# A change to a kernel

A Trainium2 kernel in Tile. Each change is traced through the code before it is run; then its result is given, and at the end why.

## The inputs

From the reference program:

~~~python
D_MODEL = 1024
BATCH = 1
SEQ = 512
DEPTH = 2
N_A_LAYERS = DEPTH // 2
N_B_LAYERS = DEPTH - N_A_LAYERS
CONV_WIDTH = 3
D_FF = 2816
N_HEADS = 8
QK_NOPE_DIM = 128
QK_ROPE_DIM = 64
V_HEAD_DIM = 128
Q_LORA_RANK = 512
KV_LORA_RANK = 256
ROPE_THETA = 10000.0
RMS_EPS = 1e-6
Q_BLOCK = 128
kernel_name = "yoco_shortconv_mla_convffn_trunk"
_drawn_inputs = setup_inputs
def setup_inputs(seed: int = 0) -> dict:
    key = jax.random.key(seed)
    ks = jax.random.split(key, 24)
    f32 = jnp.float32
    def w(k, shape, fan_in):
        return jax.random.normal(k, shape, f32) * (fan_in ** -0.5)
    def gain(k, shape):
        return 1.0 + 0.02 * jax.random.normal(k, shape, f32)
    return {
        "x": jax.random.normal(ks[0], (BATCH, SEQ, D_MODEL), f32),
        "a_mix_norm": gain(ks[1], (N_A_LAYERS, D_MODEL)),
        "a_w_in": w(ks[2], (N_A_LAYERS, D_MODEL, 3 * D_MODEL), D_MODEL),
        "a_conv": w(ks[3], (N_A_LAYERS, CONV_WIDTH, D_MODEL), CONV_WIDTH),
        "a_w_out": w(ks[4], (N_A_LAYERS, D_MODEL, D_MODEL), D_MODEL),
        "b_mix_norm": gain(ks[5], (N_B_LAYERS, D_MODEL)),
        "b_w_dq": w(ks[6], (N_B_LAYERS, D_MODEL, Q_LORA_RANK), D_MODEL),
        "b_q_norm": gain(ks[7], (N_B_LAYERS, Q_LORA_RANK)),
        "b_w_uq": w(ks[8], (N_B_LAYERS, Q_LORA_RANK, N_HEADS * (QK_NOPE_DIM + QK_ROPE_DIM)), Q_LORA_RANK),
        "b_w_o": w(ks[9], (N_B_LAYERS, N_HEADS * V_HEAD_DIM, D_MODEL), N_HEADS * V_HEAD_DIM),
        "kv_in_norm": gain(ks[10], (D_MODEL,)),
        "w_dkv": w(ks[11], (D_MODEL, KV_LORA_RANK + QK_ROPE_DIM), D_MODEL),
        "kv_norm": gain(ks[12], (KV_LORA_RANK,)),
        "w_ukv": w(ks[13], (KV_LORA_RANK, N_HEADS * (QK_NOPE_DIM + V_HEAD_DIM)), KV_LORA_RANK),
        "ffn_norm": gain(ks[14], (DEPTH, D_MODEL)),
        "ffn_w_up": w(ks[15], (DEPTH, D_MODEL, 2 * D_FF), D_MODEL),
        "ffn_conv": w(ks[16], (DEPTH, CONV_WIDTH, 2 * D_FF), CONV_WIDTH),
        "ffn_w_down": w(ks[17], (DEPTH, D_FF, D_MODEL), D_FF),
        "final_norm": gain(ks[18], (D_MODEL,)),
    }
def setup_inputs(seed=0):
    import zlib
    import numpy as np
    out = dict(_drawn_inputs(seed))
    spreads = {}
    factors = {'b_mix_norm': 8.0,
     'b_q_norm': 8.0,
     'kv_in_norm': 8.0,
     'kv_norm': 8.0,
     'ffn_norm': 3.442,
     'final_norm': 2.9}
    for name, (base, spread) in spreads.items():
        noise = np.random.default_rng([zlib.crc32(name.encode()), seed]).standard_normal(out[name].shape)
        drawn = base * np.exp(spread * noise) if base else spread * noise
        out[name] = __import__('jax').numpy.asarray(drawn.astype(out[name].dtype))
    for name, factor in factors.items():
        out[name] = (out[name] * factor).astype(out[name].dtype)
    return out
~~~

## The kernel

This version passes the check below. Parts that the changes do not touch are left out, as marked.

~~~python
from contextlib import ExitStack
import numpy as np
import concourse.bass as bass
import concourse.tile as tile
from concourse import mybir
from concourse.masks import make_identity
from concourse._compat import with_exitstack
F32 = mybir.dt.float32
F32R = mybir.dt.float32r
AF = mybir.ActivationFunctionType
ALU = mybir.AluOpType
AX = mybir.AxisListType
P = 128
T = 512
D = 1024
KD = D // P
DFF = 2816
NFF = DFF // P
FFN = [("p", 0), ("p", 1), ("p", 2), ("p", 3), ("Q", 4), ("Q", 6), ("D", 0, 0, 2), ("p", 8), ("Q", 9), ("Q", 11),
       ("p", 13), ("Q", 14), ("D", 1, 0, 2), ("Q", 16), ("p", 18), ("Q", 19), ("D", 2, 0, 1), ("p", 21),
       ("D", 2, 1, 2), ("D", 3, 0, 2)]
PARTS = [(0, 6), (6, 14), (14, 18), (18, 22)]
HID = 8
POOL = {"W11", "W12", "S1", "W22", "S3"}
NH = 8
EPS = 1e-6
SCALE = 192 ** -0.5
CB = 8
NEG = -3.0e38
G_MIX, G_FFN, G_KV, G_B, G_Q, G_C = 0, 8, 24, 32, 40, 44
C_A = 46
C_F = C_A + 24
NV = C_F + 2 * 3 * 2 * NFF
ORDER = [("v", 0), ("v", 1), ("r", 0), ("p", 0), ("r", 1), ("p", 1)]
for _h in range(NH):
# ... lines 36 to 43 left out
    ORDER += {3: [("w", 0, 0, 4)], 4: [("w", 0, 4, 8)], 5: [("w", 1, 0, 4)], 6: [("w", 2, 0, 4)],
              7: [("w", 2, 6, 8)]}.get(_h, [])
ORDER += [("a", 7), ("w", 3, 0, 8)]
def slots():
    out, open_ = [], None
    for what, *a in FFN:
        if what == "Q":
            out.append(("P1", a[0]))
            if open_ is not None:
                out += [("P4", open_), ("P3", open_), ("P6", a[0]), ("P2", a[0]), ("P5", a[0]), ("P7", a[0])]
            else:
                out += [("P2", a[0]), ("P6", a[0]), ("P5", a[0]), ("P7", a[0])]
            open_ = a[0]
        else:
            out.append((what, *a))
            if open_ is not None:
                out += [("P4", open_), ("P3", open_)]
                open_ = None
    return out
PROD = {"P1": ("W11", "B", True, 0), "P2": ("W12", "A", True, 2), "P6": ("S2", "B", False, 6),
        "P5": ("S1", "C", True, 4), "P7": ("S3", "B", False, 5), "P4": ("W22", "B", False, 7),
        "P3": ("S4", "C", False, 3)}
class Plan:
    def __init__(self):
        self.kinds, self.loads, self.part, self.open, self.j = [], [], [], 0, None
    def plain(self, blocks):
        for b in blocks:
            self.part.append(b)
            if len(self.part) == CB:
                self.kinds.append(("plain", []))
                self.loads.append(self.part)
                self.part = []
    def cols(self, name, m, ks):
        self.plain((name, k, m) for k in ks)
    def prod(self, p, name, j):
        assert not self.part
        kind = PROD[p][0]
        new = {"W11": ["11", "21"] + ["22"] * (not self.open), "W12": ["12"],
               "W22": ["22"] * (self.open > 1)}.get(kind, [])
        self.open += {"W11": 1, "S4": -1}.get(kind, 0)
        self.kinds.append((kind, new))
        j = {"W22": self.j}.get(kind, j)
        self.j = j
        for r in new:
            row, half = int(r[0]) - 1, int(r[1]) - 1
            self.loads.append([(name, 2 * i + half, row * NFF + j + s) for s in range(2) for i in range(KD // 2)])
def plan():
# ... lines 91 to 97 left out
    for m in range(KD):
        p.cols("wout", m, range(KD))
    def ffn(layer):
        for what, j, *h in slots():
            if what == "p":
                p.cols(f"up{layer}", j, range(KD))
                p.cols(f"up{layer}", NFF + j, range(KD))
            elif what == "D":
                for half in range(*h):
                    if layer == 0:
                        for m in range(4 * half, 4 * half + 4):
                            p.cols("dn0", m, range(*PARTS[j]))
                    else:
                        for k in range(*PARTS[j]):
                            p.plain(("dn1", k, 4 * half + c) for c in range(4))
            else:
                p.prod(what, f"up{layer}", j)
    ffn(0)
    for k in range(KD):
        p.plain(("wd", k, m) for m in range(3))
# ... lines 118 to 133 left out
    assert not p.part
    return p
class Weights:
    def __init__(self, nc, pool, src, prefetch):
        self.nc, self.pool, self.src = nc, pool, src
        self.kinds = plan().kinds
        self.n = len(self.kinds)
        self.raw, self.ready, self.done, self.pos, self.prefetch = 0, [], 0, 0, prefetch
        self.first, self.groups, self.extra = [], [], None
    def tile(self, tag, d, pool=None, bufs=3):
        return (pool or self.pool).tile([P, CB * P], d, tag=tag, name=f"{tag}{self.raw}_{len(self.ready)}", bufs=bufs)
    def load(self, t, a=0, z=CB):
        s = slice(a * P, z * P)
        self.nc.sync.dma_start(t[:, s], self.src[self.raw][:, s])
        if z == CB:
            self.raw += 1
        return t
    def raw_tile(self):
        return self.tile("wraw", F32)
    def spare(self, role):
        return self.tile("x" + role, F32, self.extra, 1)
    def split(self, raw, a=0, z=CB, engine=None):
        if a == 0:
            self.ready.append((self.tile("whi", F32R), self.tile("wlo", F32R)))
        hi, lo = (t[:, a * P:z * P] for t in self.ready[-1])
        raw = raw[:, a * P:z * P]
        self.nc.scalar.activation(hi, raw, AF.Copy)
        (engine or self.nc.vector).tensor_tensor(lo, raw, hi, op=ALU.subtract)
    def prepare(self):
        c = len(self.ready)
        (kind, new), V, G = self.kinds[c], self.nc.vector, self.nc.gpsimd
        e = G if kind in POOL or c in POOL else V
        if kind == "W11":
            self.groups.append({})
        g = self.groups[0 if kind in ("W22", "S4") else -1] if self.groups else None
        if kind != "W22":
            for r in new:
                g[r] = self.load(self.raw_tile() if r == "11" else self.spare(r))
        if kind == "plain":
            raw = self.first.pop(0) if self.first else self.load(self.raw_tile())
        elif kind == "S2":
            g["s3"], g["s2"] = self.spare("s3"), self.spare("s2")
            V.tensor_tensor(g["s3"], g["11"], g["21"], op=ALU.add)
            V.tensor_tensor(g["s2"], g["s3"], g["22"], op=ALU.add)
            raw = g["s2"]
        elif kind == "S1":
            raw = g["21"]
            self.sum(raw, g["22"])
        elif kind == "S3":
            raw = g["s3"]
        elif kind == "S4":
            raw = g["s2"]
            self.sum(raw, g["12"])
            self.groups.pop(0)
        else:
            raw = g[kind[1:]]
        self.split(raw, engine=e)
        if kind == "W22":
            for r in new:
                self.groups[-1][r] = self.load(self.spare(r))
    def sum(self, a, b):
        self.nc.vector.tensor_tensor(a, a, b, op=ALU.add)
    def ahead(self):
        while len(self.ready) < min(self.n, self.done + 1 + self.prefetch):
            self.prepare()
    def take(self, n=1):
        o = self.pos
        assert o + n <= CB and self.kinds[self.done][0] == "plain"
        self.ahead()
        hi, lo = self.ready[self.done]
        self.pos += n
        if self.pos == CB:
            self.pos, self.done = 0, self.done + 1
        return hi[:, o * P:(o + n) * P], lo[:, o * P:(o + n) * P]
    def chunk(self, kind):
        assert self.pos == 0 and self.kinds[self.done][0] == kind
        self.ahead()
        self.done += 1
        return self.ready[self.done - 1]
@with_exitstack
def trunk(ctx: ExitStack, tc: tile.TileContext, xT, wst, pvec, tabs, sign, gfin, out):
    nc = tc.nc
    V, S, G, PE = nc.vector, nc.scalar, nc.gpsimd, nc.tensor
    def open_(name, side):
        p = tc.tile_pool(name=name, bufs=1, side=side, reuse_waits="tile")
        return p, p.__enter__()
    def close(p):
        p[0].__exit__(None, None, None)
    cp = ctx.enter_context(tc.tile_pool(name="cp", bufs=1, side="left"))
    wp = ctx.enter_context(tc.tile_pool(name="wp", bufs=1, side="left"))
    ap_ = ctx.enter_context(tc.tile_pool(name="ap", bufs=1, side="left"))
    pp = ctx.enter_context(tc.tile_pool(name="pp", bufs=4, space=bass.MemoryType.PSUM))
    uid = [0]
    def nm(s):
        uid[0] += 1
        return f"{s}_{uid[0]}"
    turn_ = [0]
    def bank(tag=None):
        if tag is None:
            turn_[0] ^= 1
            tag = f"p{turn_[0]}"
        return pp.tile([P, T], F32, tag=tag, name=nm("ps"), bufs=4)
    W = Weights(nc, wp, wst, 2)
    pv = cp.tile([P, NV], F32, name="pv")
    G.dma_start(pv[:, :G_FFN], pvec[:, :G_FFN])
    ident = cp.tile([P, P], F32, name="ident")
    make_identity(nc, ident)
    ones_f = cp.tile([P, P], F32, name="ones_f")
    nc.gpsimd.memset(ones_f, 1.0)
    ones = cp.tile([P, P], F32R, name="ones")
    V.tensor_copy(ones, ones_f)
    S.activation(ones_f, ones_f, AF.Copy)
    def col(c):
        return pv[:, c:c + 1]
    def mm3(ps, w, a, start, stop):
        (wh, wl), (ah, al) = w, a
        PE.matmul(ps, wh, ah, start=start, stop=False)
        PE.matmul(ps, wh, al, start=False, stop=False)
        PE.matmul(ps, wl, ah, start=False, stop=stop)
    def gemm(slabs, mid=None, tag=None):
        ps = bank(tag)
        n = len(slabs)
        for i, a in enumerate(slabs):
            if mid and i == n // 2:
                mid()
            mm3(ps, W.take(), a, i == 0, i == n - 1)
        return ps
    def pair(pool, tag, bufs):
        return (pool.tile([P, T], F32R, tag=tag + "H", name=nm(tag + "H"), bufs=bufs),
                pool.tile([P, T], F32R, tag=tag + "L", name=nm(tag + "L"), bufs=bufs))
    def split(pool, tag, bufs, src, gain=None):
        hi, lo = pair(pool, tag, bufs)
        if gain is None:
            S.activation(hi, src, AF.Copy)
            V.tensor_tensor(lo, src, hi, op=ALU.subtract)
        else:
            S.activation(hi, src, AF.Copy, scale=gain)
            V.scalar_tensor_tensor(lo, src, gain, hi, op0=ALU.mult, op1=ALU.subtract)
        return hi, lo
    class Norm:
        def __init__(self):
            self.acc = ap_.tile([P, T], F32, tag="acc", name=nm("acc"), bufs=1)
            self.n = 0
        def add(self, src):
            if self.n == 0:
                S.activation(self.acc, src, AF.Square)
            else:
                sq = ap_.tile([P, T], F32, tag="sq", name=nm("sq"), bufs=2)
                S.activation(sq, src, AF.Square)
                V.tensor_tensor(self.acc, self.acc, sq, op=ALU.add)
            self.n += 1
        def sums(self, tag=None):
            hi, lo = (ap_.tile([P, T], F32R, tag="sq", name=nm("na"), bufs=2) for _ in range(2))
            S.activation(hi, self.acc, AF.Copy)
            V.tensor_tensor(lo, self.acc, hi, op=ALU.subtract)
            ps = bank(tag)
            PE.matmul(ps, ones, hi, start=True, stop=False)
            PE.matmul(ps, ones, lo, start=False, stop=True)
            c = ap_.tile([P, 16], F32, tag="nc", name=nm("nc"), bufs=2)
            d = ap_.tile([P, T], F32, tag="sq", name=nm("nd"), bufs=2)
            for b in range(4):
                bs = slice(b * P, b * P + P)
                V.tensor_tensor_reduce(out=d[:, bs], in0=ps[:, bs], in1=ident, scale=1.0, scalar=0.0,
                                       op0=ALU.mult, op1=ALU.add, accum_out=c[:, b:b + 1])
            v, t, r, e = (c[:, 4 * i:4 * i + 4] for i in range(4))
            V.tensor_scalar(v, v, 1.0 / (self.n * P), EPS, op0=ALU.mult, op1=ALU.add)
            S.activation(t, v, AF.Sqrt)
            V.reciprocal(r, t)
            V.tensor_tensor(t, v, r, op=ALU.mult)
            V.tensor_tensor(t, t, r, op=ALU.mult)
            V.tensor_scalar(t, t, -0.5, 1.5, op0=ALU.mult, op1=ALU.add)
            V.tensor_tensor(r, r, t, op=ALU.mult)
            rh = ap_.tile([P, 4], F32R, tag="nh", name=nm("nh"), bufs=2)
            S.activation(rh, r, AF.Copy)
            V.tensor_tensor(e, r, rh, op=ALU.subtract)
            self.d, self.r = [], ap_.tile([P, T], F32, tag="rstd", name=nm("rstd"), bufs=2)
            for x in (rh.bitcast(F32), e):
                d = ap_.tile([P, T], F32R, tag="sq", name=nm("nd"), bufs=2)
                for b in range(4):
                    V.tensor_scalar(d[:, b * P:b * P + P], ident, x[:, b:b + 1], None, op0=ALU.mult)
                self.d.append(d)
        def spread(self, tag=None):
            ps = bank(tag)
            for i, d in enumerate(self.d):
                PE.matmul(ps, ones, d, start=i == 0, stop=i == 1)
            S.activation(self.r, ps, AF.Copy)
    def conv(pool, tag, src, c, step, bufs=2):
        o = pool.tile([P, T], F32, tag=tag, name=nm(tag), bufs=bufs)
        S.activation(o, src, AF.Copy, scale=col(c + 2 * step))
        V.scalar_tensor_tensor(o[:, 1:], src[:, :T - 1], col(c + step), o[:, 1:], op0=ALU.mult, op1=ALU.add)
        V.scalar_tensor_tensor(o[:, 2:], src[:, :T - 2], col(c), o[:, 2:], op0=ALU.mult, op1=ALU.add)
        return o
    def scaled(pool, tag, ps, r, bufs=2):
        o = pool.tile([P, T], F32, tag=tag, name=nm(tag), bufs=bufs)
        V.tensor_tensor(o, ps, r, op=ALU.mult)
        return o
    def start_x(xp):
        return [tuple(xp.tile([P, 8 * 256], F32R, tag="x" + t, name=nm("x" + t), bufs=KD // 2) for t in "HL")
                for _ in range(KD // 2)]
    def slab(x, k, c):
        hi, lo = (t[:, (k % 2) * T:(k % 2) * T + T] for t in x[k // 2])
        S.activation(hi, h[k], AF.Copy, scale=col(c + k))
        V.scalar_tensor_tensor(lo, h[k], col(c + k), hi, op0=ALU.mult, op1=ALU.subtract)
        return hi, lo
    def ffn(fp, layer, x, rstd, down, between=None):
        c0, q = G_FFN + layer * KD, 256
        hid, pend, acc, first = {}, [], {}, []
        hg = [tuple(t[:, (k % 2) * T:(k % 2) * T + T] for t in x[k // 2]) for k in range(KD)]
        def work(n):
            for _ in range(min(n, len(pend))):
                pend.pop(0)()
        def sums(i):
            v, w = (fp.tile([P, 4 * q], F32, tag="xs", name=nm("xs"), bufs=3) for _ in range(2))
            for k in (2 * i, 2 * i + 1):
                S.activation(v[:, (k % 2) * T:(k % 2) * T + T], h[k], AF.Copy, scale=col(c0 + k))
            x11, x12, x21, x22 = (v[:, b * q:b * q + q] for b in range(4))
            t1, t3, n2, t4 = (w[:, b * q:b * q + q] for b in range(4))
            V.tensor_tensor(t1, x11, x12, op=ALU.subtract)
            V.tensor_tensor(t3, x22, x12, op=ALU.subtract)
            V.scalar_tensor_tensor(n2, t1, -1.0, x22, op0=ALU.mult, op1=ALU.subtract)
            V.scalar_tensor_tensor(t4, n2, -1.0, x21, op0=ALU.mult, op1=ALU.subtract)
            hi, lo = (t[:, 4 * q:] for t in x[i])
            S.activation(hi, w, AF.Copy)
            V.tensor_tensor(lo, w, hi, op=ALU.subtract)
        def tail(j, g, u):
            def conv1(src, n):
                c = C_F + layer * 6 * NFF + n * NFF + j
                o = bank("p1")
                S.activation(o, src, AF.Copy, scale=col(c + 4 * NFF))
                V.scalar_tensor_tensor(o[:, 1:], src[:, :T - 1], col(c + 2 * NFF), o[:, 1:], op0=ALU.mult, op1=ALU.add)
                V.scalar_tensor_tensor(o[:, 2:], src[:, :T - 2], col(c), o[:, 2:], op0=ALU.mult, op1=ALU.add)
                return o
            def one():
                sg = fp.tile([P, T], F32, tag="sg", name=nm("sg"), bufs=1)
                S.activation(sg, conv1(g, 0), AF.Silu)
                cell.append(sg)
            def two():
                o = conv1(u, 1)
                V.tensor_tensor(o, o, cell[0], op=ALU.mult)
                hid[j] = split(fp, "hid", HID, o)
            cell = []
            pend.extend([one, two])
        def pair(j, pss):
            xs = fp.tile([P, 2, T], F32, tag="xs", name=nm("xs"), bufs=3)
            for n in range(2):
                V.tensor_tensor(xs[:, n], pss[n], rstd[0], op=ALU.mult)
            tail(j, xs[:, 0], xs[:, 1])
# ... lines 381 to 393 left out
        def after(p, j):
            a = acc[j]
            def keep(tag):
                a[tag] = fp.tile([P, T], F32, tag=tag, name=nm(tag), bufs=2 if tag == "kb" else 1)
                S.activation(a[tag], a["B"], AF.Copy)
            def out(n, half, src, sign):
                o = a["x"][n][:, :, half * q:half * q + q]
                r = rstd[0]
                r = bass.AP(r.tensor, r.offset + half * q, [r.ap[0], [0, 2], [1, q]])
                src = src.rearrange("p (s t) -> p s t", s=2)
                if sign > 0:
                    V.tensor_tensor(o, src, r, op=ALU.mult)
                else:
                    V.scalar_tensor_tensor(o, src, -1.0, r, op0=ALU.mult, op1=ALU.mult)
            def add(b, tag):
                t = fp.tile([P, T], F32, tag="ct", name=nm("ct"), bufs=1)
                V.tensor_tensor(t, a[b], a[tag], op=ALU.add)
                return t
            if p == "P1":
                keep("ka")
            elif p == "P6":
                keep("kb")
            elif p == "P2":
                a["x"] = [fp.tile([P, 2, T], F32, tag="xs", name=nm("xs"), bufs=3) for _ in range(2)]
                out(0, 0, add("A", "ka"), 1)
            elif p == "P7":
                keep("kc")
                out(1, 1, add("C", "kc"), -1)
            elif p == "P4":
                out(1, 0, a["B"], -1)
            elif p == "P3":
                out(0, 1, add("C", "kb"), 1)
                for s in range(2):
                    tail(j + s, a["x"][0][:, s], a["x"][1][:, s])
        for what, j, *hs in slots():
            if what == "p":
                mid = (lambda: norm.sums("p0")) if rstd[0] is None and first else None
                pss = [gemm(hg, mid, "p1")]
                work(1)
                pss.append(gemm(hg, None, "p1"))
                if rstd[0] is None and not first:
                    first.append((j, pss))
                    continue
                if mid:
                    norm.spread("p0")
                    rstd[0] = norm.r
                    pair(*first[0])
                    pend.extend(lambda i=i: sums(i) for i in range(KD // 2))
                pair(j, pss)
                if between and j in (2, 3):
                    pend.append(lambda n=j - 2: between(n))
                work(2)
            elif what == "D":
                for half in range(*hs):
                    for _ in down(j, half, hid):
                        work(1)
            else:
                product(what, j)
                after(what, j)
                work(1)
        work(len(pend))
    h, hg = [], []
    norm = Norm()
    hp = open_("hg0", "left")
    def load_x(n):
        for _ in range(n):
            t = ap_.tile([P, T], F32, tag="h", name=nm("h"), bufs=KD)
            nc.sync.dma_start(t, xT[len(h)])
            h.append(t)
    def split_x(n):
        for _ in range(n):
            hg.append(split(hp[1], "hg", KD, h[len(hg)], col(G_MIX + len(hg))))
# ... lines 466 to 485 left out
    split_x(2)
    W.split(w0[2])
    split_x(3)
    fpp = open_("f0", "right")
    fp = fpp[1]
    rstd = None
    ys = []
    def mix(m, pc, ph, pb):
        cn = scaled(fp, "gn0", pc, rstd)
        hn = scaled(fp, "gn1", ph, rstd)
        V.tensor_tensor(cn, cn, hn, op=ALU.mult)
        cc = conv(fp, "gc0", cn, C_A + m, KD)
        bn = scaled(fp, "gc1", pb, rstd)
        V.tensor_tensor(bn, bn, cc, op=ALU.mult)
        ys.append(split(fp, "hid", KD, bn))
    for m in range(KD):
# ... lines 502 to 510 left out
        pss = [(gemm(hg, norm.sums if m == 1 else None), gemm(hg), gemm(hg))]
        if m == 1:
            norm.spread()
            rstd = norm.r
            pss.insert(0, first)
        for i, (pc, ph, pb) in enumerate(pss, m + 1 - len(pss)):
            mix(i, pc, ph, pb)
    close(hp)
    xp = open_("x0", "left")
    W.extra = xp[1]
    norm, x = Norm(), start_x(xp[1])
    for m in range(KD):
        ps = gemm(ys)
        V.tensor_tensor(h[m], ps, h[m], op=ALU.add)
        slab(x, m, G_FFN)
        norm.add(h[m])
    close(fpp)
    fpp = open_("f1", "right")
    hp, hg = [], []
    def down0(part, half, hid):
        nonlocal norm
        if part == 3 and half == 0:
            close(xp)
            hp.append(open_("hg1", "left"))
            norm = Norm()
        for m in range(4 * half, 4 * half + 4):
            ps = gemm([hid[j] for j in range(*PARTS[part])])
            V.tensor_tensor(h[m], ps, h[m], op=ALU.add)
            if part == 3:
                hg.append(split(hp[0][1], "hg", KD, h[m], col(G_KV + m)))
                norm.add(h[m])
            yield
    ffn(fpp[1], 0, x, [None], down0)
    close(fpp)
    hp = hp[0]
    ao = open_("ao", "right")
    aa = open_("at", "right")
    at = aa[1]
    if True:
        mask = at.tile([P, T], F32, name="mask")
        ct = at.tile([P, 2, T], F32, name="ct")
        sg = at.tile([P, 1], F32, name="sg")
# ... lines 553 to 567 left out
        hg = hb
        cn, norm = [], Norm()
# ... lines 570 to 573 left out
        ks = at.tile([P, T], F32, tag="tm", name="ks", bufs=5)
# ... lines 575 to 593 left out
        vs, kro = {}, []
        def values(half):
            wv = [W.take(4) for _ in range(2)]
            for tb in range(4):
# ... lines 598 to 613 left out
        def rope(half):
            pa, pb = gemm(ql), gemm(ql, None if half else normq.spread)
            a, b = (scaled(at, "tm", ps, normq.r, 5) for ps in (pa, pb))
            t, u = (at.tile([P, T], F32, tag="tm", name=nm("rp"), bufs=5) for _ in range(2))
# ... lines 618 to 624 left out
            for i in range(4):
                q = at.tile([P, T], F32R, tag="qr", name=nm("qr"), bufs=NH)
# ... lines 627 to 629 left out
        qk, es, pts, os_, sums = {}, {}, {}, {}, {}
# ... lines 631 to 635 left out
        def scores(hd):
            kn, qn = qk.pop(hd)
            for i in range(4):
# ... lines 639 to 646 left out
                e = at.tile([P, n], F32, tag=f"e{i}", name=nm("e"), bufs=1)
                st = at.tile([P, 4], F32, tag="st", name=nm("st"), bufs=4)
# ... lines 649 to 655 left out
        def turn(hd):
            pts[hd] = pt = [at.tile([P, 1664], F32R, tag=f"pt{i}", name=nm("pt"), bufs=1) for i in range(2)]
# ... lines 658 to 676 left out
        norm = Norm()
# ... lines 678 to 693 left out
    fpp = open_("f2", "right")
    fp = fpp[1]
    if True:
        fin, r = [], {}
        ss = [ap_.tile([P, 8], F32, name=f"ss{tb}") for tb in range(4)]
        def residual(half):
            tp = [bank() for _ in range(4)]
            for tb in range(4):
                for k in range(4):
                    PE.transpose(tp[tb][:, k * P:k * P + P], h[4 * half + k][:, tb * P:tb * P + P], ident)
            for tb in range(4):
                r[tb, half] = ap_.tile([P, T], F32, tag="h", name=nm("r"), bufs=KD)
                S.activation(r[tb, half], tp[tb], AF.Copy)
        def store(tb):
            for i in range(2):
                x, c, gf = r[tb, i], ss[tb][:, 7:8], fin[0]
                if i == 0 or tb == 2:
                    S.activation(x, x, AF.Copy, scale=c)
                else:
                    V.scalar_tensor_tensor(x, x, c, gf[:, T:], op0=ALU.mult, op1=ALU.mult)
                nc.sync.dma_start(out[tb * P:tb * P + P, i * T:i * T + T], x)
        def down1(part, half, hid):
            ks = list(range(*PARTS[part]))
            n, end = len(ks), part == len(PARTS) - 1
            if end and half == 0:
                close(xp)
                fin.extend([open_("fin", "left")])
                fin.insert(0, fin[0][1].tile([P, D], F32, name="gf"))
                nc.sync.dma_start(fin[0], gfin.partition_broadcast(P))
            gf, last = fin[0] if fin else None, end and half == 1
            ws = [None] * n
            cuts = [[(0, T)]] * 4
            if last:
                cuts = cuts[:3] + [[(0, T // 2), (T // 2, T)]]
            ps = [[bank() for _ in c] for c in cuts]
            def step(tb, k, i):
                a, z = cuts[tb][i]
                (wh, wl), (ah, al) = (x[:, a:z] for x in ws[k]), (x[:, tb * P:tb * P + P] for x in hid[ks[k]])
                o = ps[tb][i][:, :z - a]
                PE.matmul(o, ah, wh, start=k == 0, stop=False)
                PE.matmul(o, ah, wl, start=False, stop=False)
                PE.matmul(o, al, wh, start=False, stop=k == n - 1)
            nk = 0 if last else n
            for k in range(nk):
                ws[k] = W.take(4)
                for tb in range(4):
                    for i in range(len(cuts[tb])):
                        step(tb, k, i)
                yield
            for k in range(nk, n):
                ws[k] = W.take(4)
            for tb in range(4):
                x, c = r[tb, half], [ss[tb][:, i:i + 1] for i in range(8)]
                for i, (a, z) in enumerate(cuts[tb]):
                    for k in range(nk, n):
                        step(tb, k, i)
                    V.tensor_tensor(x[:, a:z], ps[tb][i][:, :z - a], x[:, a:z], op=ALU.add)
                    if end:
                        sq = ap_.tile([P, T], F32, tag="sq", name=nm("sq"), bufs=2)
                        if len(cuts[tb]) == 1:
                            S.activation(sq[:, a:z], x[:, a:z], AF.Square, accum_out=c[half + i])
                        else:
                            V.tensor_tensor_reduce(out=sq[:, a:z], in0=x[:, a:z], in1=x[:, a:z], scale=1.0,
                                                   scalar=0.0, op0=ALU.mult, op1=ALU.add, accum_out=c[half + i])
                if end and half == 0:
                    V.tensor_tensor(x, x, gf[:, :T], op=ALU.mult)
                    V.tensor_scalar(c[3], c[0], 1.0 / D, EPS, op0=ALU.mult, op1=ALU.add)
                if last:
                    for i in range(len(cuts[tb])):
                        V.scalar_tensor_tensor(c[3], c[1 + i], 1.0 / D, c[3], op0=ALU.mult, op1=ALU.add)
                    S.activation(c[4], c[3], AF.Sqrt)
                    V.reciprocal(c[5], c[4])
                    V.scalar_tensor_tensor(c[6], c[5], c[5], c[3], op0=ALU.mult, op1=ALU.mult)
                    V.tensor_scalar(c[6], c[6], -0.5, 1.5, op0=ALU.mult, op1=ALU.add)
                    V.tensor_tensor(c[7], c[5], c[6], op=ALU.mult)
                    if tb == 2:
                        G.tensor_tensor(x, x, gf[:, T:], op=ALU.mult)
                    store(tb)
            yield
        ffn(fp, 1, x, [None], down1, residual)
    close(fpp)
    close(fin[1])
    assert W.done == W.n
def _blocks(w):
    k, m = w.shape
    return w.reshape(k // P, P, m // P, P).transpose(0, 2, 1, 3)
# ... lines 780 to 792 left out
    loads = plan().loads
# ... lines 794 to 799 left out
    def c(v):
        return np.asarray(v).reshape(-1, P).T
# ... lines 802 to 805 left out
def _tables():
# ... lines 807 to 812 left out
    return np.stack([np.tile(c, (4, 1)), np.tile(s, (4, 1)), mask]).astype(f)
def kernel(**inputs):
# ... lines 815 to 826 left out
    args = [nc.dram_tensor(k, a.shape, F32, kind="ExternalInput").ap() for k, a in arrays.items()]
    args.append(nc.dram_tensor("out", (T, D), F32, kind="ExternalOutput").ap())
# ... lines 829 to 833 left out
~~~

## The check

Each version is built for the chip and then run in the instruction-level simulator with its race detector on. The run must end, and the outputs must be finite and agree with the reference within bounds. A version can fail by a data race, a semaphore race, a deadlock, NaN or inf, wrong values, a read of memory that it has not written, or a refusal by the build. The simulator fills memory that was never written with NaN and refuses most reads of bytes that still belong to an earlier tile. Tile gives a tile its slot at its first write; tiles of one tag take their slots in the order in which the code first writes them, while other ready work may be reordered; a deadlock over slots is found when the kernel is built. The race detector takes semaphore waits and drains, with what follows from them, as order. Queue order serves between TensorE's matmuls and transposes, except in the row-tile case below; on another engine it does not order a compute instruction's write after an earlier compute instruction's read, whatever the distance. It also counts as data races, when nothing orders them, two engines on one PSUM bank and 32-partition quadrant, reads included; two matmuls from different row tiles of one tiling mode into one bank and quadrant; and two Pool instructions in which different Q7 cores both read or both write the same 16 partitions, the cores being counted from each operand's start partition. A wait on an engine's compute instruction covers its earlier compute instructions. Most reads of SBUF or PSUM bytes last written under another tensor's name are refused, padding included.

## Change 1, to the kernel above

~~~diff
--- before.py
+++ after.py
@@ -14,14 +14,17 @@
 T = 512
 D = 1024
 KD = D // P
+Q = T // 2
 DFF = 2816
 NFF = DFF // P
-FFN = [("p", 0), ("p", 1), ("p", 2), ("p", 3), ("Q", 4), ("Q", 6), ("D", 0, 0, 2), ("p", 8), ("Q", 9), ("Q", 11),
-       ("p", 13), ("Q", 14), ("D", 1, 0, 2), ("Q", 16), ("p", 18), ("Q", 19), ("D", 2, 0, 1), ("p", 21),
-       ("D", 2, 1, 2), ("D", 3, 0, 2)]
-PARTS = [(0, 6), (6, 14), (14, 18), (18, 22)]
+PARTS = [(0, 4), (4, 8), (8, 12), (12, 16), (16, 22)]
 HID = 8
-POOL = {"W11", "W12", "S1", "W22", "S3"}
+FFN = [[("p", 0), ("p", 1), ("Q", 2)], [("p", 0), ("p", 1), ("p", 2), ("p", 3)]]
+for _l in range(2):
+    FFN[_l] += [("Q", 4 + 2 * _i, _i // 2, 4 * (_i % 2), 4 * (_i % 2) + 4) for _i in range(7)]
+    FFN[_l] += [("Q", 18), ("p", 20), ("p", 21), ("D", 3, 4, 8)]
+FFN[0] += [("E", 4)]
+FFN[1] += [("R", 0), ("R", 1), ("E", 4)]
 NH = 8
 EPS = 1e-6
 SCALE = 192 ** -0.5
@@ -44,28 +47,23 @@
     ORDER += {3: [("w", 0, 0, 4)], 4: [("w", 0, 4, 8)], 5: [("w", 1, 0, 4)], 6: [("w", 2, 0, 4)],
               7: [("w", 2, 6, 8)]}.get(_h, [])
 ORDER += [("a", 7), ("w", 3, 0, 8)]
-def slots():
-    out, open_ = [], None
-    for what, *a in FFN:
+def slots(layer):
+    out = []
+    for what, *a in FFN[layer]:
         if what == "Q":
-            out.append(("P1", a[0]))
-            if open_ is not None:
-                out += [("P4", open_), ("P3", open_), ("P6", a[0]), ("P2", a[0]), ("P5", a[0]), ("P7", a[0])]
-            else:
-                out += [("P2", a[0]), ("P6", a[0]), ("P5", a[0]), ("P7", a[0])]
-            open_ = a[0]
+            out += [(p, a[0]) for p in ("P1", "P2", "P6", "P5", "P7")]
+            if len(a) > 1:
+                out.append(("D", *a[1:]))
+            out += [("P4", a[0]), ("P3", a[0])]
         else:
             out.append((what, *a))
-            if open_ is not None:
-                out += [("P4", open_), ("P3", open_)]
-                open_ = None
     return out
 PROD = {"P1": ("W11", "B", True, 0), "P2": ("W12", "A", True, 2), "P6": ("S2", "B", False, 6),
         "P5": ("S1", "C", True, 4), "P7": ("S3", "B", False, 5), "P4": ("W22", "B", False, 7),
         "P3": ("S4", "C", False, 3)}
 class Plan:
     def __init__(self):
-        self.kinds, self.loads, self.part, self.open, self.j = [], [], [], 0, None
+        self.kinds, self.loads, self.part = [], [], []
     def plain(self, blocks):
         for b in blocks:
             self.part.append(b)
@@ -78,12 +76,8 @@
     def prod(self, p, name, j):
         assert not self.part
         kind = PROD[p][0]
-        new = {"W11": ["11", "21"] + ["22"] * (not self.open), "W12": ["12"],
-               "W22": ["22"] * (self.open > 1)}.get(kind, [])
-        self.open += {"W11": 1, "S4": -1}.get(kind, 0)
+        new = {"W11": ["11", "21", "22"], "W12": ["12"]}.get(kind, [])
         self.kinds.append((kind, new))
-        j = {"W22": self.j}.get(kind, j)
-        self.j = j
         for r in new:
             row, half = int(r[0]) - 1, int(r[1]) - 1
             self.loads.append([(name, 2 * i + half, row * NFF + j + s) for s in range(2) for i in range(KD // 2)])
@@ -98,19 +92,18 @@
     for m in range(KD):
         p.cols("wout", m, range(KD))
     def ffn(layer):
-        for what, j, *h in slots():
+        for what, j, *h in slots(layer):
             if what == "p":
                 p.cols(f"up{layer}", j, range(KD))
                 p.cols(f"up{layer}", NFF + j, range(KD))
-            elif what == "D":
-                for half in range(*h):
-                    if layer == 0:
-                        for m in range(4 * half, 4 * half + 4):
-                            p.cols("dn0", m, range(*PARTS[j]))
-                    else:
-                        for k in range(*PARTS[j]):
-                            p.plain(("dn1", k, 4 * half + c) for c in range(4))
-            else:
+            elif what == "D" or what == "E" and layer == 0:
+                for m in range(*(h or (0, KD))):
+                    p.cols(f"dn{layer}", m, range(*PARTS[j]))
+            elif what == "E":
+                for half in range(2):
+                    for k in range(*PARTS[j]):
+                        p.plain(("dn1", k, 4 * half + c) for c in range(4))
+            elif what != "R":
                 p.prod(what, f"up{layer}", j)
     ffn(0)
     for k in range(KD):
@@ -134,12 +127,12 @@
     assert not p.part
     return p
 class Weights:
-    def __init__(self, nc, pool, src, prefetch):
+    def __init__(self, nc, pool, src):
         self.nc, self.pool, self.src = nc, pool, src
         self.kinds = plan().kinds
         self.n = len(self.kinds)
-        self.raw, self.ready, self.done, self.pos, self.prefetch = 0, [], 0, 0, prefetch
-        self.first, self.groups, self.extra = [], [], None
+        self.raw, self.ready, self.done, self.pos = 0, [], 0, 0
+        self.first, self.group, self.extra = [], {}, None
     def tile(self, tag, d, pool=None, bufs=3):
         return (pool or self.pool).tile([P, CB * P], d, tag=tag, name=f"{tag}{self.raw}_{len(self.ready)}", bufs=bufs)
     def load(self, t, a=0, z=CB):
@@ -152,49 +145,46 @@
         return self.tile("wraw", F32)
     def spare(self, role):
         return self.tile("x" + role, F32, self.extra, 1)
-    def split(self, raw, a=0, z=CB, engine=None):
+    def split(self, raw, a=0, z=CB):
         if a == 0:
-            self.ready.append((self.tile("whi", F32R), self.tile("wlo", F32R)))
+            pool, n = (self.extra, 1) if self.extra and len(self.ready) % 4 == 3 else (self.pool, 3)
+            self.ready.append(tuple(self.tile(t, F32R, pool, n) for t in ("whi", "wlo")))
         hi, lo = (t[:, a * P:z * P] for t in self.ready[-1])
         raw = raw[:, a * P:z * P]
         self.nc.scalar.activation(hi, raw, AF.Copy)
-        (engine or self.nc.vector).tensor_tensor(lo, raw, hi, op=ALU.subtract)
+        self.nc.vector.tensor_tensor(lo, raw, hi, op=ALU.subtract)
     def prepare(self):
         c = len(self.ready)
-        (kind, new), V, G = self.kinds[c], self.nc.vector, self.nc.gpsimd
-        e = G if kind in POOL or c in POOL else V
-        if kind == "W11":
-            self.groups.append({})
-        g = self.groups[0 if kind in ("W22", "S4") else -1] if self.groups else None
-        if kind != "W22":
-            for r in new:
-                g[r] = self.load(self.raw_tile() if r == "11" else self.spare(r))
+        (kind, new), g = self.kinds[c], self.group
+        for r in new:
+            g[r] = self.load(self.raw_tile() if r == "11" else self.spare(r))
         if kind == "plain":
             raw = self.first.pop(0) if self.first else self.load(self.raw_tile())
+        elif kind == "W11":
+            g["s3"] = self.spare("s3")
+            self.add(g["s3"], g["11"], g["21"])
+            raw = g["11"]
         elif kind == "S2":
-            g["s3"], g["s2"] = self.spare("s3"), self.spare("s2")
-            V.tensor_tensor(g["s3"], g["11"], g["21"], op=ALU.add)
-            V.tensor_tensor(g["s2"], g["s3"], g["22"], op=ALU.add)
+            g["s2"] = self.spare("s2")
+            self.add(g["s2"], g["s3"], g["22"])
             raw = g["s2"]
         elif kind == "S1":
             raw = g["21"]
-            self.sum(raw, g["22"])
+            self.add_to(raw, g["22"])
         elif kind == "S3":
             raw = g["s3"]
         elif kind == "S4":
             raw = g["s2"]
-            self.sum(raw, g["12"])
-            self.groups.pop(0)
+            self.add_to(raw, g["12"])
         else:
             raw = g[kind[1:]]
-        self.split(raw, engine=e)
-        if kind == "W22":
-            for r in new:
-                self.groups[-1][r] = self.load(self.spare(r))
-    def sum(self, a, b):
-        self.nc.vector.tensor_tensor(a, a, b, op=ALU.add)
+        self.split(raw)
+    def add(self, o, a, b):
+        self.nc.vector.tensor_tensor(o, a, b, op=ALU.add)
+    def add_to(self, a, b):
+        self.nc.gpsimd.dma_start(a, b, accum_op=ALU.add)
     def ahead(self):
-        while len(self.ready) < min(self.n, self.done + 1 + self.prefetch):
+        while len(self.ready) < min(self.n, self.done + (4 if self.extra else 3)):
             self.prepare()
     def take(self, n=1):
         o = self.pos
@@ -233,7 +223,7 @@
             turn_[0] ^= 1
             tag = f"p{turn_[0]}"
         return pp.tile([P, T], F32, tag=tag, name=nm("ps"), bufs=4)
-    W = Weights(nc, wp, wst, 2)
+    W = Weights(nc, wp, wst)
     pv = cp.tile([P, NV], F32, name="pv")
     G.dma_start(pv[:, :G_FFN], pvec[:, :G_FFN])
     ident = cp.tile([P, P], F32, name="ident")
@@ -335,26 +325,36 @@
         S.activation(hi, h[k], AF.Copy, scale=col(c + k))
         V.scalar_tensor_tensor(lo, h[k], col(c + k), hi, op0=ALU.mult, op1=ALU.subtract)
         return hi, lo
-    def ffn(fp, layer, x, rstd, down, between=None):
-        c0, q = G_FFN + layer * KD, 256
+    def xsums(x, i, c0):
+        q = Q
+        v, w = (W.spare(t) for t in (("s3", "s2"), ("12", "22"))[i % 2])
+        for k in (2 * i, 2 * i + 1):
+            S.activation(v[:, (k % 2) * T:(k % 2) * T + T], h[k], AF.Copy, scale=col(c0 + k))
+        x11, x12, x21, x22 = (v[:, b * q:b * q + q] for b in range(4))
+        t1, t3, n2, t4 = (w[:, b * q:b * q + q] for b in range(4))
+        V.tensor_tensor(t1, x11, x12, op=ALU.subtract)
+        V.tensor_tensor(t3, x22, x12, op=ALU.subtract)
+        V.scalar_tensor_tensor(n2, t1, -1.0, x22, op0=ALU.mult, op1=ALU.subtract)
+        V.scalar_tensor_tensor(t4, n2, -1.0, x21, op0=ALU.mult, op1=ALU.subtract)
+        hi, lo = (t[:, 4 * q:] for t in x[i])
+        S.activation(hi, w, AF.Copy)
+        V.tensor_tensor(lo, w, hi, op=ALU.subtract)
+    fin, r = [], {}
+    def residual(half):
+        tp = [bank() for _ in range(4)]
+        for tb in range(4):
+            for k in range(4):
+                PE.transpose(tp[tb][:, k * P:k * P + P], h[4 * half + k][:, tb * P:tb * P + P], ident)
+        for tb in range(4):
+            r[tb, half] = ap_.tile([P, T], F32, tag="h", name=nm("r"), bufs=KD)
+            S.activation(r[tb, half], tp[tb], AF.Copy)
+    def ffn(fp, layer, x, rstd, last, late=()):
+        q = Q
         hid, pend, acc, first = {}, [], {}, []
         hg = [tuple(t[:, (k % 2) * T:(k % 2) * T + T] for t in x[k // 2]) for k in range(KD)]
         def work(n):
             for _ in range(min(n, len(pend))):
                 pend.pop(0)()
-        def sums(i):
-            v, w = (fp.tile([P, 4 * q], F32, tag="xs", name=nm("xs"), bufs=3) for _ in range(2))
-            for k in (2 * i, 2 * i + 1):
-                S.activation(v[:, (k % 2) * T:(k % 2) * T + T], h[k], AF.Copy, scale=col(c0 + k))
-            x11, x12, x21, x22 = (v[:, b * q:b * q + q] for b in range(4))
-            t1, t3, n2, t4 = (w[:, b * q:b * q + q] for b in range(4))
-            V.tensor_tensor(t1, x11, x12, op=ALU.subtract)
-            V.tensor_tensor(t3, x22, x12, op=ALU.subtract)
-            V.scalar_tensor_tensor(n2, t1, -1.0, x22, op0=ALU.mult, op1=ALU.subtract)
-            V.scalar_tensor_tensor(t4, n2, -1.0, x21, op0=ALU.mult, op1=ALU.subtract)
-            hi, lo = (t[:, 4 * q:] for t in x[i])
-            S.activation(hi, w, AF.Copy)
-            V.tensor_tensor(lo, w, hi, op=ALU.subtract)
         def tail(j, g, u):
             def conv1(src, n):
                 c = C_F + layer * 6 * NFF + n * NFF + j
@@ -393,60 +393,75 @@
                     PE.matmul(o, wl[:, w], ah, start=False, stop=z, skip_group_check=True)
         def after(p, j):
             a = acc[j]
-            def keep(tag):
-                a[tag] = fp.tile([P, T], F32, tag=tag, name=nm(tag), bufs=2 if tag == "kb" else 1)
-                S.activation(a[tag], a["B"], AF.Copy)
-            def out(n, half, src, sign):
-                o = a["x"][n][:, :, half * q:half * q + q]
-                r = rstd[0]
+            def room(n):
+                a[n] = fp.tile([P, 2, T], F32, tag="xs", name=nm("xs"), bufs=3)
+            def part(n, half):
+                return a[n][:, :, half * q:half * q + q]
+            def bank_(b):
+                return a[b].rearrange("p (s t) -> p s t", s=2)
+            def keep(n, half):
+                S.activation(part(n, half), bank_("B"), AF.Copy)
+            def out(n, half, sign, b=None):
+                o, r = part(n, half), rstd[0]
                 r = bass.AP(r.tensor, r.offset + half * q, [r.ap[0], [0, 2], [1, q]])
-                src = src.rearrange("p (s t) -> p s t", s=2)
+                if b:
+                    V.tensor_tensor(o, bank_(b), o, op=ALU.add)
                 if sign > 0:
-                    V.tensor_tensor(o, src, r, op=ALU.mult)
+                    V.tensor_tensor(o, o, r, op=ALU.mult)
                 else:
-                    V.scalar_tensor_tensor(o, src, -1.0, r, op0=ALU.mult, op1=ALU.mult)
-            def add(b, tag):
-                t = fp.tile([P, T], F32, tag="ct", name=nm("ct"), bufs=1)
-                V.tensor_tensor(t, a[b], a[tag], op=ALU.add)
-                return t
+                    V.scalar_tensor_tensor(o, o if b else bank_("B"), -1.0, r, op0=ALU.mult, op1=ALU.mult)
             if p == "P1":
-                keep("ka")
+                room("g")
+                keep("g", 0)
             elif p == "P6":
-                keep("kb")
-            elif p == "P2":
-                a["x"] = [fp.tile([P, 2, T], F32, tag="xs", name=nm("xs"), bufs=3) for _ in range(2)]
-                out(0, 0, add("A", "ka"), 1)
+                keep("g", 1)
             elif p == "P7":
-                keep("kc")
-                out(1, 1, add("C", "kc"), -1)
+                work(len(pend))
+                room("u")
+                keep("u", 1)
+                out("g", 0, 1, "A")
+                out("u", 1, -1, "C")
             elif p == "P4":
-                out(1, 0, a["B"], -1)
+                out("u", 0, -1)
             elif p == "P3":
-                out(0, 1, add("C", "kb"), 1)
+                out("g", 1, 1, "C")
                 for s in range(2):
-                    tail(j + s, a["x"][0][:, s], a["x"][1][:, s])
-        for what, j, *hs in slots():
+                    tail(j + s, a["g"][:, s], a["u"][:, s])
+        def step(part, m):
+            ps = gemm([hid[j] for j in range(*PARTS[part])], None, "p1")
+            V.tensor_tensor(h[m], ps, h[m], op=ALU.add)
+        for what, j, *hs in slots(layer):
             if what == "p":
-                mid = (lambda: norm.sums("p0")) if rstd[0] is None and first else None
-                pss = [gemm(hg, mid, "p1")]
+                none = rstd[0] is None
+                if j == NFF - 1:
+                    W.extra = None
+                tag = "p0" if none and not first else "p1"
+                pss = [gemm(hg, (lambda: norm.sums("p0")) if none and first else None, tag)]
                 work(1)
-                pss.append(gemm(hg, None, "p1"))
-                if rstd[0] is None and not first:
+                pss.append(gemm(hg, None, tag))
+                if none and not first:
                     first.append((j, pss))
                     continue
-                if mid:
+                if none:
                     norm.spread("p0")
                     rstd[0] = norm.r
                     pair(*first[0])
-                    pend.extend(lambda i=i: sums(i) for i in range(KD // 2))
+                    pair(j, pss)
+                    for f in late:
+                        f()
+                    continue
+                work(1 if j < 4 else len(pend))
                 pair(j, pss)
-                if between and j in (2, 3):
-                    pend.append(lambda n=j - 2: between(n))
-                work(2)
+                work(1)
             elif what == "D":
-                for half in range(*hs):
-                    for _ in down(j, half, hid):
-                        work(1)
+                for m in range(*hs):
+                    step(j, m)
+                    work(1)
+            elif what == "E":
+                last(j, hid, work)
+            elif what == "R":
+                work(len(pend))
+                residual(j)
             else:
                 product(what, j)
                 after(what, j)
@@ -486,8 +501,8 @@
     split_x(2)
     W.split(w0[2])
     split_x(3)
-    fpp = open_("f0", "right")
-    fp = fpp[1]
+    fpp, fm = open_("f0", "right"), open_("fm", "right")
+    fp = fm[1]
     rstd = None
     ys = []
     def mix(m, pc, ph, pb):
@@ -497,7 +512,7 @@
         cc = conv(fp, "gc0", cn, C_A + m, KD)
         bn = scaled(fp, "gc1", pb, rstd)
         V.tensor_tensor(bn, bn, cc, op=ALU.mult)
-        ys.append(split(fp, "hid", KD, bn))
+        ys.append(split(fpp[1], "hid", KD, bn))
     for m in range(KD):
         if m == 0:
             pc, ph, pb = (bank() for _ in range(3))
@@ -515,6 +530,7 @@
             pss.insert(0, first)
         for i, (pc, ph, pb) in enumerate(pss, m + 1 - len(pss)):
             mix(i, pc, ph, pb)
+    close(fm)
     close(hp)
     xp = open_("x0", "left")
     W.extra = xp[1]
@@ -524,23 +540,25 @@
         V.tensor_tensor(h[m], ps, h[m], op=ALU.add)
         slab(x, m, G_FFN)
         norm.add(h[m])
+        if m % 2:
+            xsums(x, m // 2, G_FFN)
     close(fpp)
     fpp = open_("f1", "right")
     hp, hg = [], []
-    def down0(part, half, hid):
+    def last0(part, hid, work):
         nonlocal norm
-        if part == 3 and half == 0:
-            close(xp)
-            hp.append(open_("hg1", "left"))
-            norm = Norm()
-        for m in range(4 * half, 4 * half + 4):
-            ps = gemm([hid[j] for j in range(*PARTS[part])])
+        work(1)
+        close(xp)
+        hp.append(open_("hg1", "left"))
+        norm = Norm()
+        for m in range(KD):
+            if m == 1:
+                work(4)
+            ps = gemm([hid[j] for j in range(*PARTS[part])], None, "p0")
             V.tensor_tensor(h[m], ps, h[m], op=ALU.add)
-            if part == 3:
-                hg.append(split(hp[0][1], "hg", KD, h[m], col(G_KV + m)))
-                norm.add(h[m])
-            yield
-    ffn(fpp[1], 0, x, [None], down0)
+            hg.append(split(hp[0][1], "hg", KD, h[m], col(G_KV + m)))
+            norm.add(h[m])
+    ffn(fpp[1], 0, x, [None], last0)
     close(fpp)
     hp = hp[0]
     ao = open_("ao", "right")
@@ -694,16 +712,7 @@
     fpp = open_("f2", "right")
     fp = fpp[1]
     if True:
-        fin, r = [], {}
         ss = [ap_.tile([P, 8], F32, name=f"ss{tb}") for tb in range(4)]
-        def residual(half):
-            tp = [bank() for _ in range(4)]
-            for tb in range(4):
-                for k in range(4):
-                    PE.transpose(tp[tb][:, k * P:k * P + P], h[4 * half + k][:, tb * P:tb * P + P], ident)
-            for tb in range(4):
-                r[tb, half] = ap_.tile([P, T], F32, tag="h", name=nm("r"), bufs=KD)
-                S.activation(r[tb, half], tp[tb], AF.Copy)
         def store(tb):
             for i in range(2):
                 x, c, gf = r[tb, i], ss[tb][:, 7:8], fin[0]
@@ -712,15 +721,17 @@
                 else:
                     V.scalar_tensor_tensor(x, x, c, gf[:, T:], op0=ALU.mult, op1=ALU.mult)
                 nc.sync.dma_start(out[tb * P:tb * P + P, i * T:i * T + T], x)
+        def last1(part, hid, work):
+            work(99)
+            close(xp)
+            fin.extend([open_("fin", "left")])
+            fin.insert(0, fin[0][1].tile([P, D], F32, name="gf"))
+            nc.sync.dma_start(fin[0], gfin.partition_broadcast(P))
+            for half in range(2):
+                down1(part, half, hid)
         def down1(part, half, hid):
             ks = list(range(*PARTS[part]))
-            n, end = len(ks), part == len(PARTS) - 1
-            if end and half == 0:
-                close(xp)
-                fin.extend([open_("fin", "left")])
-                fin.insert(0, fin[0][1].tile([P, D], F32, name="gf"))
-                nc.sync.dma_start(fin[0], gfin.partition_broadcast(P))
-            gf, last = fin[0] if fin else None, end and half == 1
+            n, gf, last = len(ks), fin[0], half == 1
             ws = [None] * n
             cuts = [[(0, T)]] * 4
             if last:
@@ -739,7 +750,6 @@
                 for tb in range(4):
                     for i in range(len(cuts[tb])):
                         step(tb, k, i)
-                yield
             for k in range(nk, n):
                 ws[k] = W.take(4)
             for tb in range(4):
@@ -748,14 +758,14 @@
                     for k in range(nk, n):
                         step(tb, k, i)
                     V.tensor_tensor(x[:, a:z], ps[tb][i][:, :z - a], x[:, a:z], op=ALU.add)
-                    if end:
+                    if True:
                         sq = ap_.tile([P, T], F32, tag="sq", name=nm("sq"), bufs=2)
                         if len(cuts[tb]) == 1:
                             S.activation(sq[:, a:z], x[:, a:z], AF.Square, accum_out=c[half + i])
                         else:
                             V.tensor_tensor_reduce(out=sq[:, a:z], in0=x[:, a:z], in1=x[:, a:z], scale=1.0,
                                                    scalar=0.0, op0=ALU.mult, op1=ALU.add, accum_out=c[half + i])
-                if end and half == 0:
+                if half == 0:
                     V.tensor_tensor(x, x, gf[:, :T], op=ALU.mult)
                     V.tensor_scalar(c[3], c[0], 1.0 / D, EPS, op0=ALU.mult, op1=ALU.add)
                 if last:
@@ -769,8 +779,7 @@
                     if tb == 2:
                         G.tensor_tensor(x, x, gf[:, T:], op=ALU.mult)
                     store(tb)
-            yield
-        ffn(fp, 1, x, [None], down1, residual)
+        ffn(fp, 1, x, [None], last1, [lambda i=i: xsums(x, i, G_FFN + KD) for i in range(KD // 2)])
     close(fpp)
     close(fin[1])
     assert W.done == W.n
~~~

### Trace

1. Inventory, in diff order.
   - Header: adds `Q`. `PARTS` becomes five parts. `FFN` becomes one list per layer. `POOL` goes.
   - `slots(layer)`: each Q pair closes with P4 and P3 before the next opens.
   - `Plan`: each W11 loads 11, 21 and 22. D and E chunks replace the old D.
   - `Weights`: every fourth whi/wlo pair lives in `self.extra`. The window grows to 4, s3 is summed at W11, and two sums become accumulating DMAs.
   - `sums` leaves `ffn` for `trunk` as `xsums`; `residual`, `fin` and `r` move up within `trunk`, ahead of `ffn`. `xsums` uses the spares.
   - `after`: ka, kb, kc and ct disappear, and the results are built in xs tiles.
   - `step`, E and R replace the `down` generators; `hid` timing changes.
   - Mixer: `fm` is split from `f0`. `last0` and `last1` replace `down0` and `down1`'s outer role.

2. Chunk alignment. A `p` slot is 16 blocks, or 2 chunks. A D slot is 4 columns times 4 hids, 16 blocks, so 2 chunks. E in layer 0 is 8 times 6, or 48 blocks, and in layer 1 it is 2 times 6 times 4, also 48: 6 chunks each. `assert not self.part` and `self.pos == 0` hold at each product. `step` calls `gemm` over `hid` of the part and takes the blocks in the order of `p.cols`. `down1` takes 4 blocks per k, matching E in layer 1.

3. Load order. W11 calls `load` for 11, 21, 22, and the plan appends the same three. W12 loads 12. The single dict `self.group` is refilled only at the next W11, which follows S4 in `slots`. In between, W22 reads `g["22"]` and S4 reads `g["s2"]` and `g["12"]`; neither is overwritten early.

4. Strassen operands. S2 is 11+21+22, through s3 then s2. S1 makes 21+22 in place, after s3 has read 21. S3 uses s3, and S4 adds 12 to s2 after the S2 split. The values equal the old ones.

5. Is `self.nc.gpsimd.dma_start(a, b, accum_op=ALU.add)` legal and ordered? The Trainium skill's DMA page ties accumulation to the GpSimd path and warns that the destination is read and later written with nothing holding the bytes. For `g["21"]`, earlier accesses are the sync load and the VectorE add into s3. For `g["s2"]`, they are the add and both split reads. All are recorded accesses of the destination tile, so the DMA waits for them, and the following `activation(hi, raw, ...)` waits for the DMA. No second accumulate touches the same tile. Both sides are F32 with 1024 contiguous elements per partition, so there is no cast. This closes.

6. Weight slots. With `extra`, chunks done to done+3 are prepared. Any four consecutive chunks hold exactly one index with remainder 3, leaving three in the pool of three. At the moment `extra` is set, an older remainder-3 chunk may sit in the pool, so a new split may have to wait for the current chunk's matmuls. Those matmuls do not need the new chunk, so there is no cycle.

7. Could an extra whi tile be live at `close(xp)`? `W.extra = None` is set at j = 21 with chunks i to i+2 already prepared, i being p21's first. p21 and D(3,4,8) consume i to i+3 before E. Every tile in `xp` has its last read in the code before the close. S4 of pair 18 has been prepared before p20 starts, so no later `spare` meets None.

8. `hid` slots, 8 buffers. hid 8 and 9 come in Q10 and replace 0 and 1, last read by D(0,4,8) in Q6. hid 12 comes after D(1,4,8) in Q10. hid 16 comes after D(2,4,8) in Q14. hid 20 differs: `two` for 20 runs at p21's first `work(1)`, while hid 12 is still read by D(3,4,8) afterwards. Is this a deadlock?

9. Follow it. After p20, `pair(20)` queues one and two, and `work(1)` runs one. p21 runs two: `conv1` fills a p1 bank, the multiply finishes in that bank, then `split` waits for hid 12. sg is already free, so one(21) proceeds. After D's m = 4 step, two(21) fills another p1 bank and its split also waits. D's gemms for m = 5, 6, 7 need p1 banks: two of four are held, two remain. They read hid 12 to 15, weights and h[m], and none of these needs hid 20 or 21. Weight splits and the h additions are other ready work that may go ahead of the waiting writes. Tag order is kept for hid (20, then 21) and for p1. After m = 7 the slots of 12 and 13 free, and E reads 20 and 21 later. There is no cycle, provided the scheduler passes waiting writes. Layer 1 repeats the pattern before `residual`, whose `work(len(pend))` finds nothing pending.

10. xs slots, 3 buffers. Layer 0 after p1 holds two pairs with four pending tails. Q2's P1 takes the third, and P1, P2, P6 and P5 run the four tails before P7 asks for `room("u")`. Later Qs hold g, u of the previous pair plus the new g, and the `work(1)` calls after the previous pair's P3 and the new pair's P1, P2 and P6 release the former before P7 asks for `room("u")`. p3 in layer 1 finds xs of 0 and 1 released. p20 drains the pending list before `pair`.

11. `after` values. P1 and P6 copy B to g's two halves, P7 copies it to u's second half. `out("g", 0, 1, "A")` gives (A+B1)·r, `out("u", 1, -1, "C")` gives −(C+B7)·r, P4 gives −B·r, and P3 gives (C+B6)·r. These match the old expressions. All four 256-column quarters are written before `tail` reads them. Each VectorE op has at most one PSUM input. The `product` lines are partly left out.

12. `xsums`. In layer 0 it runs for odd m, after both h tiles of the pair are updated and before D changes h. In layer 1 `late` runs at p1, also before any D. Each call writes v and w fully, and the upper half of x[i] is 1024 columns wide. The spares are F32 of 1024 columns. In layer 1 calls 0 and 2 give the same tile name for xs3, since no load lies between. Is this refused? Loop tiles normally share one name and tag, and each call makes a new tile; readers use the latest writer. No printed line rejects it, but it stays a small doubt.

13. Space in f1, in KiB: wp 36, ap about 26.2, cp about 2.8; x0 64 + 20 + 8 = 92; f1 32 + 12 + 2 = 46. The total is about 203, against about 208. The old version had 84 in x0 and 56 in f1, about 205. x1's opening beside other pools is in left-out lines.

14. End of layer 1. `down1` with `last` takes 24 blocks, 3 chunks, all held together. Each whi/wlo tag has 3 pool slots and no chunk follows, so it fits. It uses 5 banks over p0 and p1, at most 3 of one tag. `gf` is loaded before its first read. The four r tiles of each residual half are written after all transposes of that half, so h slots are free.

15. PSUM elsewhere. In the first p slots p0 carries two gemm banks, `sums` and `spread`, four in all. The pools `f0` and `fm` close in stack order.

16. Weighing. No certain fault appears. The riskiest new access is the `split` of hid 20 into hid 12's slot before D(3,4,8) in code order. It closes because that D needs only hid 12 to 15 and has two free p1 banks. Repeated names and left-out lines carry the remaining risk. The forecast is a pass.

Verdict before the run: it passes the check (chance of passing: 73 in 100).

### Result

The version passed the check. It also gave the right result on a Trainium2 chip.

## Why change 1 passed

A near version deadlocked:

~~~text
DeadlockException: Deadlock detected!
Tile x21138_167_7462 (needed by I-7463, InstDMACopy from kernel.py::140) is waiting for a slot of tag 'x21' of pool 'x1' (bufs=1); all of that tag's slots are held by x21132_158_7097.
Tile x12134_159_7154 (needed by I-7155, InstDMACopy from kernel.py::140) is waiting for a slot of tag 'x12' of pool 'x1' (bufs=1); all of that tag's slots are held by x12134_159_7130.
Tile x22134_159_7131 (needed by I-7134, InstTensorTensor from kernel.py::334) is waiting for a slot of tag 'x22' of pool 'x1' (bufs=1); all of that tag's slots are held by x22133_158_7099.
[cut]
~~~

From that version to this one (the hunks that bear on the fault; 5 others are left out):

~~~diff
--- before.py
+++ after.py
@@ -178,11 +179,11 @@
         else:
             raw = g[kind[1:]]
-        self.split(raw, keep=kind in ("W12", "S2", "W22", "S4"))
+        self.split(raw)
     def add(self, o, a, b):
-        self.nc.vector.tensor_tensor(*(t.bitcast(F32) for t in (o, a, b)), op=ALU.add)
+        self.nc.vector.tensor_tensor(o, a, b, op=ALU.add)
     def add_to(self, a, b):
-        self.nc.gpsimd.dma_start(a.bitcast(F32), b.bitcast(F32), accum_op=ALU.add)
+        self.nc.gpsimd.dma_start(a, b, accum_op=ALU.add)
     def ahead(self):
-        while len(self.ready) < min(self.n, self.done + 1 + self.prefetch):
+        while len(self.ready) < min(self.n, self.done + (4 if self.extra else 3)):
             self.prepare()
     def take(self, n=1):
@@ -444,6 +447,9 @@
                     rstd[0] = norm.r
                     pair(*first[0])
-                    pend.extend(late)
-                work(1 if late and j < 4 else len(pend))
+                    pair(j, pss)
+                    for f in late:
+                        f()
+                    continue
+                work(1 if j < 4 else len(pend))
                 pair(j, pss)
                 work(1)
~~~

The riskiest point is the one-buffer spares. The weight groups use five of them through `W.spare`, and `xsums` borrows four of these: s3, s2, 12 and 22.

In layer 1, number p0's first chunk 0. W11 of `("Q", 4)` is then chunk 8. At p1's last `take`, `done` is 3, so `done + 4` prepares only chunks 0 to 6. `for f in late: f()` followed by `continue` runs all four `xsums` there, ahead of any layer-1 group load. Later loads simply wait for finished scratch.

The near version's `prefetch` value is not printed, but the tile numbers in the message fit the same window of four. It used `pend.extend(late)`. After p1, four `xsums` calls and two tail calls were left. The first `xsums` ran between p2's gemms. The second gemm reached `done` = 5 and prepared W11, which took x21 and x22. The next `xsums` took x12 and then asked for x22.

The message fits. `x22134_159_7131` waits behind `x22133_158_7099`, the group's 22. `x12134_159_7154`, likely W12's load, waits behind `x12134_159_7130`, likely the `xsums` tile. The group's 22 is last read by the W22 split. W12 needs x12, and x12 stays held until `xsums` gets x22. Tiles of one tag are first written in code order, so the W22 split's `whi` tile likely waits behind that of W12's split, and W12's split needs x12. That likely closes the cycle; the near version's `split` body and the lines of `product` are not printed. The next group's x21 (167 = 158 + 7 products + 2 D chunks) queues behind it.

The rules used are slot at first write and tag order, both stated in the check.

The trace in hindsight. The forecast was right. The pass rests mainly on steps 6 to 10, but the decisive reason is missing. Step 12 checks `xsums` against D's change of h and against repeated names. It never asks whether a weight group already holds the 12, 22, s3 or s2 spare. Step 16 therefore names hid 20 as the riskiest access, while the near run broke on the spares.

The result settles step 9's proviso that the scheduler passes waiting writes. It also settles step 12's doubt about names; the message itself prints two tiles based on `x12134_159` with different suffixes. Space in step 13 recounts to about 203 KiB and fits. Steps 11 and 13 rested partly on left-out lines: `product`, and the opening of x1.

To carry over. When scratch work borrows one-buffer tags that a prefetcher also fills, count the prefetch window at the exact call that borrows them, and check that no group whose release depends on a later load of those tags is already held.
